# A change to a kernel

A Trainium2 kernel in raw Bass. Each change is traced through the code before it is run; then its result is given, and at the end why.

## The inputs

From the reference program:

~~~python
D_MODEL = 1024
BATCH = 1
SEQ = 256
DEPTH = 1
DEC_BATCH = 1
DEC_SEQ = 1024
PAST_LEN = 512
GRID_W = 64
EPS = 1e-6
H_A = 8
DK = 128
DV = 128
CONV_W = 5
CHUNK = 64
S5_W = 1024
S5_P = 16
S5_G = S5_W // S5_P
S5_N = 64
D_FF = -(-8 * D_MODEL // (3 * 256)) * 256
QKV_DIM = 2 * H_A * DK + H_A * DV
Z_DIM = H_A * DV
IN_DIM = QKV_DIM + Z_DIM + 4 * H_A + S5_W + 2 * D_MODEL
kernel_name = 'bidir_deltanet_s5_prefix_dit_step'
~~~

The reference program's inputs, by name, type and shape:

~~~text
x_prompt: float32 [1, 256, 1024]
x_sample: float32 [1, 1024, 1024]
c: float32 [1, 1024]
state_delta: float32 [1, 1, 2, 8, 128, 128]
state_s5_re: float32 [1, 1, 2, 64, 64]
state_s5_im: float32 [1, 1, 2, 64, 64]
c_ctx: float32 [1024]
w_ada: float32 [1, 1024, 6144]
b_ada: float32 [1, 6144]
norm1: float32 [1, 1024]
w_in: float32 [1, 1024, 7200]
conv_w: float32 [1, 5, 3072]
a_log: float32 [1, 2, 8]
dt_bias: float32 [1, 2, 8]
dn_norm: float32 [1, 128]
w_br_a: float32 [1, 1024, 1024]
s5_a_re: float32 [1, 2, 64, 64]
s5_a_im: float32 [1, 2, 64, 64]
s5_log_dt: float32 [1, 2, 64]
s5_b_re: float32 [1, 2, 64, 64, 16]
s5_b_im: float32 [1, 2, 64, 64, 16]
s5_c_re: float32 [1, 2, 64, 16, 64]
s5_c_im: float32 [1, 2, 64, 16, 64]
s5_d: float32 [1, 64, 16]
w_glu: float32 [1, 1024, 1024]
b_glu: float32 [1, 1024]
w_br_b: float32 [1, 1024, 1024]
w_out: float32 [1, 1024, 1024]
norm2: float32 [1, 1024]
w_gu: float32 [1, 1024, 5632]
w_down: float32 [1, 2816, 1024]
norm_f: float32 [1024]
~~~

## The kernel

This version passes the check below. Parts that the changes do not touch are left out, as marked.

~~~python
from contextlib import ExitStack
import numpy as np
import concourse.bass as bass
from concourse import mybir
F32 = mybir.dt.float32
BF16 = mybir.dt.bfloat16
ALU = mybir.AluOpType
ACT = mybir.ActivationFunctionType
P = 128
D = 1024
KT = D // P
NS, NP_ = 1024, 256
T = NS + NP_
CHUNKS = ((0, 512), (512, 512), (1024, 256))
SEGS = ((0, NS, 0), (NS, NP_, 1))
GRID_W = 64
# ... lines 17 to 21 left out
NPACK = NC_S + NC_P
# ... lines 23 to 34 left out
LEVELS = 6
# ... lines 36 to 43 left out
def constants():
# ... lines 45 to 50 left out
    rows = np.concatenate([np.sin(r), np.cos(r)], 0).astype(np.float32)
# ... lines 52 to 75 left out
    K = Names()
    K.nc, K.i, K.o, K.c = nc, ins, outs, consts
    def sb(name, shape, dt=F32, stack=ctx):
        return stack.enter_context(nc.sbuf_tensor(name, list(shape), dt))
    def ps(name, shape, stack):
        return stack.enter_context(nc.psum_tensor(name, list(shape), F32))
    K.phase_sems = []
    def sem(name):
        K.phase_sems.append(nc.alloc_semaphore(name=name))
        return K.phase_sems[-1]
    K.sb, K.ps, K.sem = sb, ps, sem
    K.hn = sb("hn", [P, 2, KT, T], BF16)
    K.w_raw = sb("w_raw", [P, 2, KT, P])
    K.w_pair = sb("w_pair", [P, 2, 2, KT, P], BF16)
    K.ident = sb("ident", [P, P])
    K.ones = sb("ones", [P, P])
    K.eps = sb("eps", [P, 1])
    K.mod = sb("mod", [P, 6 * KT, 2])
    K.vec = sb("vec", [P, 7 * KT + 1])
    K.conv_w = sb("conv_w_t", [P, CONV_W * 3 * H])
    K.norm_g = [K.vec[:, j * KT:(j + 1) * KT] for j in (2, 3, 4)]
    K.b_glu = K.vec[:, 5 * KT:6 * KT]
    K.s5_d = K.vec[:, 6 * KT:7 * KT]
    K.dn_norm = K.vec[:, 7 * KT:7 * KT + 1]
    K.mul1 = sb("mul1", [P, KT, 2])
    K.mul2 = sb("mul2", [P, KT, 2])
    K.w_loaded = [sem("w_loaded_0"), sem("w_loaded_1")]
    K.w_high = sem("w_high")
    K.w_low = sem("w_low")
    K.tile_done = sem("tile_done")
    K.tile_read = [sem("tile_read_0"), sem("tile_read_1")]
    K.pulse = sem("pulse")
    K.scratch_x = nc.dram_tensor("scratch_x", [P, KT, T], F32, kind="Internal").ap()
    K.scratch_o = nc.dram_tensor("scratch_o", [H, P, 2, T], BF16, kind="Internal").ap()
    K.scratch_u = nc.dram_tensor("scratch_u", [KT, P, L5, NC5], F32, kind="Internal").ap()
    K.scratch_y = nc.dram_tensor("scratch_y", [KT, P, L5, NC5], F32, kind="Internal").ap()
    K.q = 0
# ... lines 113 to 118 left out
def load_tile(K, sync, q, slot, src, kt=KT):
# ... lines 120 to 122 left out
def split_high(K, act, q, slot, kt=KT):
# ... lines 124 to 126 left out
def split_low(K, pool, q, slot, kt=KT):
# ... lines 128 to 131 left out
def multiply_part(K, pe, slot, out, x, first, n, kt=KT):
    for i in range(first, first + n):
        k, (w, a), (c0, cn) = i // 9, PASSES[i // 3 % 3], CHUNKS[i % 3]
        mm = pe.matmul(out[:, c0:c0 + cn], K.w_pair[:, slot, w, k, :], x[:, a, k, c0:c0 + cn],
                       start=i < 3, stop=i >= 9 * kt - 3)
    if first + n == 9 * kt:
        mm.then_inc(K.tile_done, 1)
def multiply_tile(K, pe, q, slot, out, x, kt=KT):
# ... lines 140 to 161 left out
    for slot in range(2):
# ... lines 163 to 165 left out
    for slot in range(2):
        split_low(K, pool, q, slot, kt)
def stream(K, block, loops, following, before=None):
# ... lines 169 to 173 left out
        for (name, n, q), after in zip(loops, order):
# ... lines 175 to 180 left out
        for (name, n, q), after in zip(loops, order):
# ... lines 182 to 185 left out
def phase_input(K):
    nc = K.nc
    with ExitStack() as outer, ExitStack() as st:
# ... lines 189 to 194 left out
        bias = K.sb("b_ada_rows", [2, 6 * D], stack=st)
# ... lines 196 to 200 left out
        tr = K.ps("tr", [P, 2, 512], st)
# ... lines 202 to 207 left out
        NT = T // P
        with nc.Block() as block:
            @block.sync
            def _(sync):
# ... lines 212 to 221 left out
                for half in range(2):
                    for k in range(KT):
# ... lines 224 to 226 left out
                        sync.dma_start(w[:, n % 2, :], K.i["w_ada"][0, k * P:(k + 1) * P, half * HALF:(half + 1) * HALF]).then_inc(s_w[n % 2], 16)
            @block.gpsimd
            def _(pool):
                pool.memset(K.ones[:, :], 1.0).then_inc(s_ones, 1)
                pool.memset(K.eps[:, :], EPS).then_inc(s_ones, 1)
                for c in range(2):
                    pool.dma_start(bias[c:c + 1, :], K.i["b_ada"]).then_inc(s_bias, 16)
                for s, n in ((K.w_low, 2), (K.tile_done, 2), (K.tile_read[0], 1), (K.tile_read[1], 1)):
                    pool.sem_inc(s, n)
# ... lines 236 to 240 left out
                pool.wait_ge(s_trr, 2 * NT)
# ... lines 242 to 244 left out
            def _(pe):
# ... lines 246 to 248 left out
                pe.transpose(tr[:, 1, 0:CONV_W * 3 * H], crow[:, :], K.ident[0:120, 0:120]).then_inc(s_vt, 1)
# ... lines 250 to 272 left out
                pe.wait_ge(s_trr, 2 * NT)
# ... lines 274 to 283 left out
            def _(dve):
                dve.wait_ge(s_vt, 1)
                dve.tensor_copy(K.vec[:, :], tr[:, 0, 0:7 * KT + 1])
                dve.tensor_copy(K.conv_w[:, :], tr[:, 1, 0:CONV_W * 3 * H]).then_inc(s_vec, 1)
                dve.wait_ge(s_pc, 32)
                for t in range(NT):
                    for half in range(2):
                        n = 2 * t + half
                        dve.wait_ge(s_tr, n + 1)
                        dst = x[:, half * 4:half * 4 + 4, t * P:(t + 1) * P]
                        src = tr[:, n % 2, :]
                        if t < NS // P:
                            dst = dst.rearrange("p k (r c) -> p k r c", c=GRID_W)
                            src = src.rearrange("p (k r c) -> p k r c", k=4, c=GRID_W)
                            rows = P // GRID_W
# ... lines 299 to 305 left out
                        else:
                            dve.tensor_copy(dst, src.rearrange("p (k c) -> p k c", k=4)).then_inc(s_trr, 1)
                dve.wait_ge(s_bias, 32)
                for half in range(2):
                    dve.wait_ge(s_modk, KT * (half + 1))
                    for j in range(6):
                        c = half * HALF + j * 512
                        dve.tensor_tensor(row[:, c:c + 512], acc[0:2, j, :], bias[:, c:c + 512], ALU.add).then_inc(s_modrow, 1)
                dve.wait_ge(s_modt, 1)
                dve.tensor_copy(K.mod[:, :, :], tr[:, 0, 0:12 * KT].rearrange("p (j c) -> p j c", c=2)).then_inc(s_modc, 1)
# ... lines 316 to 320 left out
                for m, j in ((K.mul1, 0), (K.mul2, 1)):
                    for c in range(2):
                        dve.tensor_tensor(m[:, :, c], m[:, :, c], K.norm_g[j], ALU.add)
        st.close()
        norm_modulate(K, outer, x, K.mul1, 0, "n1")
def rstd_stages(K, st, x, name):
    sq = K.sb(name + "_sq", [P, 2, T], stack=st)
    ss = K.ps(name + "_ss", [P, 1536], st)
    rstd = K.sb(name + "_rstd", [P, T], stack=st)
    s_sq, s_k, s_r = K.sem(name + "_squared"), K.sem(name + "_summed"), K.sem(name + "_rstd_done")
    def act_part(act):
# ... lines 332 to 336 left out
        act.activation(rstd[:, :], ss[:, 0:T], ACT.Ln, scale=1.0 / D, bias=K.eps[:, :])
        act.drain()
        act.activation(rstd[:, :], rstd[:, :], ACT.Exp, scale=-0.5).then_inc(s_r, 1)
# ... lines 340 to 343 left out
                mm = pe.matmul(ss[:, c0:c0 + cn], K.ones[:, :], sq[:, k % 2, c0:c0 + cn], start=k == 0, stop=k == KT - 1)
            mm.then_inc(s_k, 1)
    return act_part, pe_part, rstd, s_r
# ... lines 347 to 358 stand in the diff
        def _(pe):
# ... lines 360 to 377 stand in the diff
    K.beta = K.sb("beta", [P, H, NPACK], stack=outer)
    K.neg_beta = K.sb("neg_beta", [P, H, NPACK], stack=outer)
    K.cum = K.sb("cum", [P, H, NPACK], stack=outer)
    K.gamma = K.sb("gamma", [P, H, NPACK], stack=outer)
    K.to_end = K.sb("to_end", [P, H, NPACK], stack=outer)
    K.carry = K.sb("carry", [P, 2, H, NPACK], stack=outer)
    with ExitStack() as st:
# ... lines 385 to 400 left out
        s_in, s_par, s_z, s_wh, s_wl = (K.sem("ba_" + n) for n in ("in", "par", "zeroed", "high", "low"))
# ... lines 402 to 405 left out
        with K.nc.Block() as block:
# ... lines 407 to 449 left out
            def _(act):
                act.wait_ge(s_in, 32)
                act.wait_ge(s_z, 2)
                for j in range(2):
                    for d, r in rows:
                        act.activation(wp[:, j, 0, :, r:r + H], w[:, :, 2 * H * j + H * d:2 * H * j + H * (d + 1)], ACT.Copy).then_inc(s_wh, 1)
# ... lines 456 to 471 left out
                act.activation(e_row[:, :], e_row[:, :], ACT.Ln, bias=K.ones[0:64, 0:1]).then_inc(s_act, 1)
# ... lines 473 to 479 left out
            def _(dve):
                dve.wait_ge(s_par, 64)
                dve.wait_ge(s_mm, 2)
                dve.tensor_scalar(s_row[:, :], pa[0:64, 0:T], par[:, 0:1], None, ALU.add).then_inc(s_dve, 2)
# ... lines 484 to 491 left out
                for d, r in rows:
# ... lines 493 to 505 left out
                for out, src in ((K.beta, pb), (K.cum, pa)):
                    v = src[:, 0:T].rearrange("p (t r) -> p r t", r=64)
                    for d, r in rows:
# ... lines 509 to 512 left out
                dve.wait_ge(s_tr, 3)
                g = pb[:, 0:T].rearrange("p (r t) -> p r t", t=NPACK)
                for d, r in rows:
# ... lines 516 to 522 stand in the diff
    nc = K.nc
    with ExitStack() as st:
        N = PADW - CONV_W + 1
# ... lines 526 to 531 left out
        uv, wk = vi, xi
# ... lines 533 to 553 left out
        gemm_out = bank[:, D_RING + S_RING:8, :].rearrange("p b c -> p (b c)")
# ... lines 555 to 572 left out
        s.dt = K.sem("h_dt")
        s.dtb = K.sem("h_dtb")
        s.mt = K.sem("h_mt")
# ... lines 576 to 582 stand in the diff
        s.o_sum = K.sem("h_o_sum")
        s.o_sq = K.sem("h_o_sq")
        s.o_rstd = K.sem("h_o_rstd")
# ... lines 586 to 595 left out
        SEG = ((0, NC_S, 0, 0), (NC_S, NC_P, NS, NS + CONV_W - 1))
        toks = lambda x, t0, n: x[:, t0:t0 + n * C].rearrange("p (t c) -> p t c", c=C)
        grp = lambda g: slice(4 * g, 4 * g + 4)
        NG = NPACK // 4
        class Ring:
            def __init__(self, full, free, first, size, uses):
                self.full, self.free, self.first, self.size, self.uses = full, free, first, size, uses
            def bank(self, n):
                return bank[:, self.first + n % self.size, :]
            def to_write(self, pe, h, n):
                pe.wait_ge(self.free, h * self.uses + n + 1)
                return self.bank(n)
            def to_read(self, eng, h, n):
                eng.wait_ge(self.full, h * self.uses + n + 1)
                return self.bank(n)
        rd = Ring(s.full_d, s.free_d, 0, D_RING, D_USES)
# ... lines 612 to 621 stand in the diff
            s_q[i], n = n, n + 1
            if i in TURN_AFTER:
                s_ot[TURN_AFTER[i]], n = n, n + 1
# ... lines 625 to 631 stand in the diff
            @block.sync
            def _(sync):
                for dst, name in ((level[:, :, :], "level"), (level0_t[:, :], "level0_t"), (seen[:, :], "seen")):
                    sync.dma_start(dst, K.c[name]).then_inc(s.consts, 16)
# ... lines 636 to 638 left out
                def inputs(h):
                    sync.wait_ge(s.head_end, 4 * h + 4)
                    sync.wait_ge(s.s_store, 32 * h + 32)
                    sync.sem_inc(K.pulse, 1)
# ... lines 643 to 653 left out
            def _(pool):
# ... lines 655 to 657 left out
                pool.sem_inc(s.free_d, D_RING)
                pool.sem_inc(s.free_s, S_RING)
                pool.sem_inc(s.head_end, 4)
                def zeros_around():
                    for a in (0, 2 + NS, 2 * CONV_W - 4 + NS + NP_ + 0):
                        n = 4 if a == 2 + NS else 2
# ... lines 664 to 669 left out
                def head(h, following):
                    pool.wait_ge(s.head_end, 4 * h + 4)
                    pool.wait_ge(s.s_store, 32 * h + 32)
                    pool.sem_inc(K.pulse, 1)
                    pool.memset(state[:, 1, :, :], 0.0).then_inc(s.state_zero, 1)
                    pool.wait_ge(s.dt, h + 1)
# ... lines 676 to 682 stand in the diff
                    else:
                        low_pair(K, pool, q0 + 2 * H, "u")
                    pool.sem_inc(s.head_end, 1)
# ... lines 686 to 691 left out
            def _(pe):
# ... lines 693 to 695 left out
                assert PART * POINTS == 9 * KT
                def tile_part(h, t, first, n):
# ... lines 698 to 701 left out
                    multiply_part(K, pe, slot, gemm_out, K.hn, first, n)
# ... lines 703 to 706 left out
                def head(h, following):
                    pe.wait_ge(s.head_end, 4 * h + 4)
                    n = S_SS
                    for j in range(2):
                        pe.wait_ge(s.squared, 2 * h + j + 1)
                        for c0, cn in ((0, 512), (512, 512), (1024, PADW - 1024 - CONV_W + 1)):
                            b = rs.to_write(pe, h, n)
                            pe.matmul(b[:, 0:cn], K.ones[:, :], sq[:, j, c0:c0 + cn], start=True, stop=True).then_inc(rs.full, 1)
                            n += 1
                    pe.wait_ge(s.pick_in, 16 * (h + 1))
                    for j, (t0, tn) in enumerate(((0, 8), (8, 8), (16, 4))):
                        b = rd.to_write(pe, h, D_DT + j)
                        pe.matmul(b[:, 0:tn * C], pick_h[:, :], K.cum_row[:, t0:t0 + tn, :], start=True, stop=True).then_inc(rd.full, 1)
                    pe.wait_ge(s.turned_packs, 3 * h + 2)
                    for g in range(NG):
                        for j, rhs in enumerate((kp, qp)):
# ... lines 723 to 725 left out
                            mm.then_inc(rd.full, 1)
                    for g in range(NG):
                        pe.wait_ge(s.mt, NG * h + g + 1)
# ... lines 729 to 731 left out
                        mm.then_inc(rd.full, 1)
                    pe.wait_ge(s.turned_packs, 3 * h + 3)
                    for l in range(1, LEVELS):
                        for j, src in enumerate((kp, vt)):
                            b = quad(rs.to_write(pe, h, S_KT + 2 * (l - 1) + j))
                            for t in range(4):
                                mm = pe.transpose(b[:, t, :], src[:, 4 * (l - 1) + t, :], K.ident[:, :])
                            mm.then_inc(rs.full, 1)
                        n = D_LEVEL[l]
                        for g in range(NG):
                            pe.wait_ge(s.inv, NG * (LEVELS * h + l - 1) + g + 1)
                            b = quad(rd.to_write(pe, h, n))
# ... lines 744 to 746 left out
                            mm.then_inc(rd.full, 1)
                        for g in range(NG):
                            pe.wait_ge(s.vmask, NG * ((LEVELS - 1) * h + l - 1) + g + 1)
                            if l < LEVELS - 1:
                                b = quad(rd.to_write(pe, h, n))
# ... lines 752 to 754 left out
                                mm.then_inc(rd.full, 1)
                            b = quad(rd.to_write(pe, h, n))
                            n += 1
                            for t in range(4):
                                mm = pe.matmul(b[:, t, :], vi[:, 4 * g + t, :], xti[:, 4 * g + t, :], start=True, stop=True)
                            mm.then_inc(rd.full, 1)
# ... lines 761 to 780 stand in the diff
                        if i == 0:
                            pe.wait_ge(rd.free, h * D_USES + D_SCAN + 3)
                        b = rd.bank(D_SCAN + 3 * i)
                        for d in range(2):
                            mm = pe.matmul(b[64 * d:64 * d + 64, 0:P], wk[:, t, 64 * d:64 * d + 64], state[:, q, d, :], start=True, stop=True)
                        mm.then_inc(rd.full, 1)
                        b = rs.to_write(pe, h, s_q[i])
                        for d in range(2):
                            mm = pe.matmul(b[64 * d:64 * d + 64, 0:P], qp[:, t, 64 * d:64 * d + 64], state[:, q, d, :], start=True, stop=True)
                        mm.then_inc(rs.full, 1)
# ... lines 791 to 795 left out
                        b = rd.bank(D_SCAN + 3 * i + 1)
                        pe.matmul(b[:, 0:2 * P], kd[:, t, :], u[:, i % 2, :, :].rearrange("p d c -> p (d c)"), start=True, stop=True).then_inc(rd.full, 1)
                        if i:
                            pe.wait_ge(s.o_add, NPACK * h + i)
                        b = rd.bank(D_SCAN + 3 * i + 2)
                        pe.matmul(b[:, 0:P], at[:, t, :], u[:, i % 2, 0, :], start=True, stop=False)
                        pe.matmul(b[:, 0:P], at[:, t, :], u[:, i % 2, 1, :], start=False, stop=True).then_inc(rd.full, 1)
                        if following:
                            next_head(h, i, 1)
                        if i in TURN_AFTER:
                            g = TURN_AFTER[i]
                            pe.wait_ge(s.o_add, NPACK * h + i + (i == NPACK - 1))
                            b = quad(rs.to_write(pe, h, s_ot[g]))
                            for j in range(4):
                                mm = pe.transpose(b[:, j, :], op[:, 4 * g + j, :], K.ident[:, :])
                            mm.then_inc(rs.full, 1)
                    pe.wait_ge(s.o_sq, h + 1)
# ... lines 813 to 819 stand in the diff
                with pe.Fori(0, H - 1) as h:
                    head(h, True)
                head(H - 1, False)
            @block.scalar
            def _(act):
                def high_part(h, t):
                    split_high(K, act, q0 + 2 * h + t // 2, t % 2)
                def copy_raw(h, t):
                    wait_tile(K, act, q0 + 2 * h + t // 2, t % 2)
                    for a, n, _ in SEGS:
                        b = a if t == 3 else 2 + a + (4 if a else 0)
                        i = act.activation(raw[t][:, b:b + n], gemm_out[:, a:a + n], ACT.Copy)
# ... lines 832 to 835 left out
                def head(h, following):
# ... lines 837 to 849 left out
                    for j in range(2):
                        for m, (c0, cn) in enumerate(((0, 512), (512, 512), (1024, PADW - 4 - 1024))):
                            b = rs.to_read(act, h, S_SS + 3 * j + m)
                            act.activation(os_[:, j, c0:c0 + cn], b[:, 0:cn], ACT.Ln, bias=K.eps[:, :]).then_inc(rs.free, 1)
                        act.drain()
                        act.activation(os_[:, j, 0:PADW - 4], os_[:, j, 0:PADW - 4], ACT.Exp, scale=-0.5).then_inc(s.inv_norm, 1)
                    act.wait_ge(s.dt_log, h + 1)
                    act.activation(dt[:, :, :], dt[:, :, :], ACT.Exp).then_inc(s.dt, 1)
                    for j, x in enumerate((kp, qp)):
                        act.wait_ge(s.packed, 2 * h + j + 1)
                        for t0, tn, _, _ in SEG:
                            i = act.activation(x[:, t0:t0 + tn, C:P], x[:, t0:t0 + tn, 0:C][:, ::-1], ACT.Copy)
                        i.then_inc(s.turned_packs, 1)
                    act.drain().then_inc(s.turned_packs, 1)
                    for g in range(NG):
                        b = quad(rs.to_read(act, h, S_KT + 2 * g))
                        for t in range(4):
                            act.activation(gk[:, 4 * g + t, :], b[:, t, :], ACT.Copy, scale=hs[:, 3, 4 * g + t:4 * g + t + 1])
                        for t in range(4):
                            i = act.activation(kd[:, 4 * g + t, :], b[:, t, :], ACT.Copy, scale=hs[:, 4, 4 * g + t:4 * g + t + 1])
                        i.then_inc(rs.free, 1)
                        b = rs.to_read(act, h, S_KT + 2 * g + 1)
                        act.activation(vt[:, grp(g), :], quad(b), ACT.Copy).then_inc(rs.free, 1)
                        act.drain().then_inc(s.tok_v, 1)
# ... lines 874 to 886 stand in the diff
                            act.wait_ge(s.o_add, NPACK * h + i - 1)
                        act.activation(tq[:, i % 2, :], b[:, 0:P], ACT.Copy, scale=hs[:, 3, t:t + 1]).then_inc(rs.free, 1)
                        if following and i % 5 == 4:
# ... lines 890 to 897 left out
                        b = quad(rs.to_read(act, h, s_ot[g]))
# ... lines 899 to 903 left out
                        act.activation(f[:, grp(g), :], b[:, :, 0:C], ACT.Copy)
                        act.activation(r[:, first - 3:first + 1, :][:, ::-1], b[:, :, C:P], ACT.Copy).then_inc(rs.free, 1)
                    act.wait_ge(s.state_new, (h + 1) * NPACK)
                    for d in range(2):
                        act.dma_start(K.o["new_state_delta"][0, 0, d][bass.ds(h, 1)].rearrange("o k v -> (o k) v"), state[:, 1, d, :]).then_inc(s.s_store, 16)
                    act.wait_ge(s.o_sum, h + 1)
                    act.activation(sq[:, 0, 0:T], os_[:, 0, 0:T], ACT.Square).then_inc(s.o_sq, 1)
# ... lines 911 to 916 stand in the diff
                    act.wait_ge(s.o_store, 16 * h + 16)
                    act.activation(opair[:, 0, :], os_[:, 0, 0:T], ACT.Copy).then_inc(s.o_high, 1)
                    act.wait_ge(s.o_low, h + 1)
                    act.wait_ge(s.o_high, h + 1)
# ... lines 921 to 923 left out
                act.sem_inc(s.o_store, 16)
                act.sem_inc(s.s_store, 32)
# ... lines 926 to 939 left out
            def _(dve):
# ... lines 941 to 955 left out
                def head(h, following):
# ... lines 957 to 962 left out
                    for j, (t0, tn) in enumerate(((0, 8), (8, 8), (16, 4))):
                        b = rd.to_read(dve, h, D_DT + j)[:, 0:tn * C].rearrange("p (t c) -> p t c", c=C)
                        dve.tensor_tensor(dt[:, t0:t0 + tn, :], b, hs[:, 2, t0:t0 + tn].unsqueeze(2).to_broadcast([P, tn, C]), ALU.subtract).then_inc(rd.free, 1)
# ... lines 966 to 974 left out
                    for g in range(NG):
                        for j, (out, f) in enumerate(((mt, dtb), (at, dt))):
                            b = quad(rd.to_read(dve, h, D_KK + 2 * g + j))
                            for d in range(2):
                                r = slice(64 * d, 64 * d + 64)
                                i = dve.tensor_tensor(out[r, grp(g), 64 * d:64 * d + 64], b[r, :, 64 * d:64 * d + 64], f[r, grp(g), :], ALU.mult)
                            i.then_inc(rd.free, 1)
                        dve.drain().then_inc(s.mt, 1)
                    ident4 = K.ident[:, :].unsqueeze(1).to_broadcast([P, 4, P])
                    for g in range(NG):
                        b = quad(rd.to_read(dve, h, D_INV0 + g))
                        dve.tensor_tensor(xi[:, grp(g), :], b, level[:, 0, :].unsqueeze(1).to_broadcast([P, 4, P]), ALU.mult).then_inc(rd.free, 1)
                        dve.tensor_tensor(xti[:, grp(g), :], mt[:, grp(g), :], level0_t[:, :].unsqueeze(1).to_broadcast([P, 4, P]), ALU.mult)
                        dve.drain()
                        dve.tensor_tensor(xi[:, grp(g), :], ident4, xi[:, grp(g), :], ALU.subtract)
                        dve.tensor_tensor(xti[:, grp(g), :], ident4, xti[:, grp(g), :], ALU.subtract).then_inc(s.inv, 1)
                    for l in range(1, LEVELS):
                        n = D_LEVEL[l]
                        for g in range(NG):
                            b = quad(rd.to_read(dve, h, n))
                            n += 1
                            dve.tensor_tensor(vi[:, grp(g), :], b, level[:, l, :].unsqueeze(1).to_broadcast([P, 4, P]), ALU.mult).then_inc(rd.free, 1)
                            dve.drain().then_inc(s.vmask, 1)
                        for g in range(NG):
                            for x in (xi, xti) if l < LEVELS - 1 else (xti,):
                                b = quad(rd.to_read(dve, h, n))
                                n += 1
                                dve.tensor_tensor(x[:, grp(g), :], x[:, grp(g), :], b, ALU.subtract).then_inc(rd.free, 1)
# ... lines 1003 to 1011 stand in the diff
                            dve.scalar_tensor_tensor(out=u[r, i % 2, d, :], in0=b[r, 0:P], scalar=hs[r, 1, t:t + 1], in1=uv[r, t, :],
                                                     op0=ALU.mult, op1=ALU.add).then_inc(s.u if d else s.dx, 1)
                        b = rd.to_read(dve, h, D_SCAN + 3 * i + 1)
                        for d in range(2):
                            dve.scalar_tensor_tensor(out=state[:, q, d, :], in0=state[:, q, d, :], scalar=hc[:, d, t:t + 1], in1=b[:, d * P:(d + 1) * P],
                                                     op0=ALU.mult, op1=ALU.add).then_inc(s.state_new if d else s.dx, 1)
                        b = rd.to_read(dve, h, D_SCAN + 3 * i + 2)
                        dve.wait_ge(rs.free, S_USES * h + s_q[i] + 1 + S_RING)
                        dve.tensor_tensor(op[:, t, :], tq[:, i % 2, :], b[:, 0:P], ALU.add).then_inc(s.o_add, 1)
# ... lines 1021 to 1027 stand in the diff
                    dve.tensor_tensor(os_[:, 0, 0:T], os_[:, 0, 0:T], os_[:, 1, 0:T], ALU.mult)
                    dve.drain()
                    dve.scalar_tensor_tensor(out=os_[:, 0, 0:T], in0=os_[:, 0, 0:T], scalar=K.dn_norm, in1=zs[:, :],
# ... lines 1031 to 1033 left out
                    dve.tensor_tensor(opair[:, 1, :], os_[:, 0, 0:T], opair[:, 0, :], ALU.subtract).then_inc(s.o_low, 1)
# ... lines 1035 to 1045 left out
def phase_branch_a(K, mg, opairs, ys):
    q0 = K.q
    K.q += KT
    with ExitStack() as st:
# ... lines 1050 to 1056 left out
        s_in, s_v, s_g, s_hi, s_lo = (K.sem("glu_" + n) for n in ("in", "sum", "gelu", "high", "low"))
        with K.nc.Block() as block:
            @block.sync
            def _(sync):
                def load_y(j):
                    sync.wait_ge(s_g, j + 1)
                    sync.sem_inc(K.pulse, 1)
                    for dst, src in ((y, K.scratch_y), (u, K.scratch_u)):
                        sync.dma_start(dst[:, :, :], src[bass.ds(j, 1)].rearrange("o p t c -> (o p) t c")).then_inc(s_in, 16)
# ... lines 1066 to 1085 left out
            def _(act):
                act.sem_inc(s_g, 1)
                with act.Fori(0, KT) as j:
# ... lines 1089 to 1093 left out
                    act.wait_ge(s_lo, j + 1)
                    act.activation(g[:, :].rearrange("p (c t) -> p t c", t=L5), y[:, :, :], ACT.Gelu_apprx_tanh).then_inc(s_g, 1)
                    act.wait_ge(s_g, j + 2)
                    act.activation(one(ys[:, 0, :, :], j), g[:, :], ACT.Copy).then_inc(s_hi, 1)
                    split_high(K, act, q0 + j + 1, 1)
            @block.vector
            def _(dve):
                dve.sem_inc(s_mg, 1)
                dve.sem_inc(s_lo, 1)
                with dve.Fori(0, KT) as j:
                    dve.wait_ge(s_in, 32 * j + 32)
                    dve.scalar_tensor_tensor(out=y[:, :, :], in0=u[:, :, :], scalar=K.s5_d[:, bass.ds(j, 1)], in1=y[:, :, :],
                                             op0=ALU.mult, op1=ALU.add).then_inc(s_v, 1)
                    dve.wait_ge(s_hi, j + 1)
                    dve.tensor_tensor(one(ys[:, 1, :, :], j), g[:, :], one(ys[:, 0, :, :], j), ALU.subtract).then_inc(s_lo, 1)
# ... lines 1109 to 1112 left out
                    dve.sem_inc(K.tile_read[1], 1)
def phase_s5(K):
# ... lines 1115 to 1119 left out
    with ExitStack() as st:
# ... lines 1121 to 1131 left out
        with ExitStack() as s2:
# ... lines 1133 to 1135 left out
            tr = g("s5_tr", [P, 5, 2, G_S5])
# ... lines 1137 to 1145 left out
            s_nat, s_b, s_c = K.sem("s5p_nat"), K.sem("s5p_b"), K.sem("s5p_c")
            s_bm, s_bt = K.sem("s5p_b_turned"), K.sem("s5p_b_read")
            s_dt, s_xy, s_t, s_red, s_trig, s_dve, s_ct, s_ce = (K.sem("s5p_" + n) for n in ("dt", "xy", "turned", "reduced", "trig", "dve", "c_turned", "c_read"))
            dgn = lambda a: a.rearrange("d g n -> (d g) n")
            W = lambda j: w[:, j, :, :]
            def parameters(sync):
# ... lines 1152 to 1161 left out
                for j, (x, y) in enumerate((("s5_c_re", "s5_c_im"), ("s5_c_im", "s5_c_re"))):
                    for u, name in enumerate((x, y)):
                        sync.dma_start(cn[j][:, :, u, :], K.i[name][0].rearrange("d (k g) p n -> (g p) (d k) n", g=8)).then_inc(s_c, 16)
            with nc.Block() as block:
                stream(K, block, [("u", KT // 2, q0)], "branch_a", before=parameters)
                @block.tensor
                def _(pe):
# ... lines 1169 to 1172 left out
                    mm.then_inc(s_t, 1)
# ... lines 1174 to 1178 left out
                    for j in range(2):
                        rows = bn[j][:, :, :].rearrange("q u (n p) -> q p (u n)", p=P_S5)
# ... lines 1181 to 1187 left out
                    pe.wait_ge(s_c, 64)
# ... lines 1189 to 1198 left out
                def _(act):
                    def u_pair(j):
                        for slot in range(2):
                            act.wait_ge(s_st[slot], 16 * j + 16)
                            wait_tile(K, act, q0 + j, slot)
                            act.activation(u[:, slot, :, :], out[slot][:, 0:T].rearrange("p (c t) -> p t c", t=L5), ACT.Copy).then_inc(K.tile_read[slot], 1)
# ... lines 1205 to 1207 left out
                    for slot in range(2):
                        act.sem_inc(s_st[slot], 16)
# ... lines 1210 to 1217 left out
                    act.activation(W(3), W(6), ACT.Sin, scale=0.5).then_inc(s_trig, 1)
                    u_pair(0)
                    for i in range(16):
# ... lines 1221 to 1225 left out
                        act.activation(c1[64:P, d, gs, :], v(64, 0), ACT.Copy, scale=-1.0).then_inc(s_ce, 1)
                        act.wait_ge(s_ct, 2 * i + 2)
                        act.activation(c2[:, d, gs, :], bank[:, 7, 0:P].rearrange("p (g c) -> p g c", c=P_S5), ACT.Copy, scale=-1.0).then_inc(s_ce, 1)
# ... lines 1229 to 1233 left out
                def _(dve):
# ... lines 1235 to 1254 left out
                    for j in range(5):
                        dst = tr[:, j, :, :] if j < 4 else h0[:, :, :]
# ... lines 1257 to 1372 left out
        with nc.Block() as block:
# ... lines 1374 to 1509 left out
            def _(dve):
# ... lines 1511 to 1570 left out
                dve.sem_inc(s.pq, 2)
# ... lines 1572 to 1586 left out
def phase_branch_b(K, mg, ys, ys2):
# ... lines 1588 to 1590 left out
    with ExitStack() as st:
# ... lines 1592 to 1594 left out
        s_sg, s_y, s_hi, s_lo, s_t, s_mg = (K.sem("b_" + n) for n in ("sig", "y", "high", "low", "prod", "mg"))
        with K.nc.Block() as block:
            stream(K, block, [("glu", KT // 2, q0), ("branch_b", KT, q1)], "out")
            @block.tensor
            def _(pe):
# ... lines 1600 to 1602 left out
                pe.wait_ge(s_lo, KT + 1)
# ... lines 1604 to 1607 left out
            def _(act):
                act.sem_inc(s_hi, 1)
                with act.Fori(0, KT // 2) as j:
                    for slot in range(2):
                        act.wait_ge(s_y, 2 * j + 1)
                        wait_tile(K, act, q0 + j, slot)
                        act.activation(sg[:, slot, :], out[slot][:, 0:T], ACT.Sigmoid,
                                       bias=K.b_glu[:, bass.ds(2 * j + slot, 1)]).then_inc(K.tile_read[slot], 1)
                        split_high(K, act, q0 + j + 1, slot)
                    for slot in range(2):
                        act.wait_ge(s_y, 2 * j + slot + 2)
                        act.activation(one(ys2[:, 0, :, :], 2 * j + slot), y[:, slot, :], ACT.Copy).then_inc(s_hi, 1)
                with act.Fori(0, KT) as j:
                    act.wait_ge(s_t, j + 1)
# ... lines 1622 to 1626 left out
                    act.activation(one(ys[:, 0, :, :], j), one(mg, j), ACT.Copy).then_inc(s_hi, 1)
                    split_high(K, act, q1 + j + 1, 1)
            @block.vector
            def _(dve):
                for s in (s_y, s_lo, s_t):
                    dve.sem_inc(s, 1)
                with dve.Fori(0, KT // 2) as j:
                    for slot in range(2):
                        k = 2 * j + slot
                        if slot == 0:
                            dve.wait_ge(s_lo, 2 * j + 1)
                        dve.wait_ge(s_hi, 2 * j + 1)
# ... lines 1639 to 1642 left out
                    for slot in range(2):
                        k = 2 * j + slot
                        dve.wait_ge(s_y, k + 2)
                        dve.wait_ge(s_hi, k + 2)
                        dve.tensor_tensor(one(ys2[:, 1, :, :], k), y[:, slot, :], one(ys2[:, 0, :, :], k), ALU.subtract).then_inc(s_lo, 1)
                with dve.Fori(0, KT) as j:
                    wait_tile(K, dve, q1 + j, 1)
                    dve.wait_ge(K.tile_read[0], q1 + j + 2)
                    dve.tensor_tensor(y[:, 0, :], out[1][:, 0:T], sg[:, 0, :], ALU.mult).then_inc(s_t, 1)
                    dve.wait_ge(s_t, j + 2)
                    dve.sem_inc(K.tile_read[1], 1)
                    dve.tensor_tensor(one(mg, j), one(mg, j), y[:, 0, :], ALU.add).then_inc(s_mg, 1)
                    dve.wait_ge(s_hi, j + KT + 2)
# ... lines 1656 to 1688 left out
def phase_mlp(K, x, acts):
# ... lines 1690 to 1694 left out
    K.q = q
    with ExitStack() as st:
# ... lines 1697 to 1699 left out
        s_a, s_hi, s_lo, s_x = (K.sem("m_" + n) for n in ("act", "high", "low", "x"))
        with K.nc.Block() as block:
            stream(K, block, [(("gate_up_%d", "down_%d")[i % 2] % (i // 2), n, q) for i, (n, q) in enumerate(loops)], None)
            @block.tensor
            def _(pe):
                for i, (f0, n) in enumerate(parts):
# ... lines 1706 to 1708 left out
                    pe.wait_ge(s_lo, f0 + n)
# ... lines 1710 to 1713 left out
            def _(act):
                for i, (f0, n) in enumerate(parts):
                    with act.Fori(0, n) as j:
# ... lines 1717 to 1722 left out
                        act.activation(one(acts[i % 2][:, 0, :, :], j), a[:, :], ACT.Copy).then_inc(s_hi, 1)
# ... lines 1724 to 1728 left out
            def _(dve):
                dve.sem_inc(s_a, 1)
                for i, (f0, n) in enumerate(parts):
                    with dve.Fori(0, n) as j:
# ... lines 1733 to 1737 left out
                        dve.sem_inc(K.tile_read[1], 1)
                        dve.wait_ge(s_hi, f0 + j + 1)
                        dve.tensor_tensor(one(acts[i % 2][:, 1, :, :], j), a[:, :], one(acts[i % 2][:, 0, :, :], j), ALU.subtract).then_inc(s_lo, 1)
                        dve.wait_ge(s_lo, f0 + j + 1)
                    dve.drain()
                    with dve.Fori(0, KT // 2) as j:
                        for slot in range(2):
                            add_product(K, dve, loops[2 * i + 1][1] + j, 2 * j + slot, slot, out[slot], x, 5, None)
# ... lines 1746 to 1791 stand in the diff
        phase_input(K)
        end_phase(K)
        with ExitStack() as st:
# ... lines 1795 to 1812 left out
OUTS = [((1, NP_, D), "y_prompt"), ((1, NS, D), "y_sample"), ((1, 1, 2, H, DK, DK), "new_state_delta"),
# ... lines 1814 to 1829 left out
~~~

## The check

Each version is built for the chip and then run in the instruction-level simulator with its race detector on. The run must end, and the outputs must be finite and agree with the reference within bounds. A version can fail by a data race, a semaphore race, a deadlock, NaN or inf, wrong values, a read of memory that it has not written, or a refusal by the build. The simulator fills memory that was never written with NaN and refuses most reads of bytes that still belong to an earlier tile.

## Change 1, to the kernel above

~~~diff
--- before.py
+++ after.py
@@ -347,12 +347,17 @@
 def norm_modulate(K, st, x, mul, shift, name):
     t = K.sb(name + "_t", [P, 2, T], stack=st)
     act_part, pe_part, rstd, s_r = rstd_stages(K, st, x, name)
-    s_h, s_hi, s_lo = K.sem(name + "_hn"), K.sem(name + "_high"), K.sem(name + "_low")
+    s_t, s_h, s_hi, s_lo = (K.sem(name + n) for n in ("_scaled", "_hn", "_high", "_low"))
     with K.nc.Block() as block:
         @block.scalar
         def _(act):
             act_part(act)
             for k in range(KT):
+                act.wait_ge(s_t, k + 1)
+                for a, n, c in SEGS:
+                    i = act.activation(t[:, k % 2, a:a + n], t[:, k % 2, a:a + n], ACT.Identity,
+                                       scale=mul[:, k, c:c + 1], bias=K.mod[:, shift * KT + k, c:c + 1])
+                i.then_inc(s_h, 1)
                 act.wait_ge(s_h, k + 1)
                 act.activation(K.hn[:, 0, k, :], t[:, k % 2, :], ACT.Copy).then_inc(s_hi, 1)
         @block.tensor
@@ -360,18 +365,17 @@
             pe_part(pe)
         @block.vector
         def _(dve):
+            def low(k):
+                dve.wait_ge(s_hi, k + 1)
+                dve.tensor_tensor(K.hn[:, 1, k, :], t[:, k % 2, :], K.hn[:, 0, k, :], ALU.subtract).then_inc(s_lo, 1)
             dve.wait_ge(s_r, 1)
             for k in range(KT):
-                dve.tensor_tensor(t[:, k % 2, :], x[:, k, :], rstd[:, :], ALU.mult)
-                dve.drain()
-                for a, n, c in SEGS:
-                    i = dve.tensor_scalar(t[:, k % 2, a:a + n], t[:, k % 2, a:a + n], mul[:, k, c:c + 1],
-                                          K.mod[:, shift * KT + k, c:c + 1], ALU.mult, ALU.add)
-                i.then_inc(s_h, 1)
-                dve.wait_ge(s_h, k + 1)
-                dve.wait_ge(s_hi, k + 1)
-                dve.tensor_tensor(K.hn[:, 1, k, :], t[:, k % 2, :], K.hn[:, 0, k, :], ALU.subtract).then_inc(s_lo, 1)
-                dve.wait_ge(s_lo, k + 1)
+                if k >= 2:
+                    dve.wait_ge(s_lo, k - 1)
+                dve.tensor_tensor(t[:, k % 2, :], x[:, k, :], rstd[:, :], ALU.mult).then_inc(s_t, 1)
+                if k:
+                    low(k - 1)
+            low(KT - 1)
 def phase_decays(K, outer):
     rows = ((0, 0), (1, 32))
     K.cum_row = K.sb("cum_row", [64, NPACK, C], stack=outer)
@@ -516,7 +520,7 @@
                     i = dve.tensor_tensor(tmp[64 * d:64 * d + 64, :, :], g[64 * d:64 * d + 64, r:r + H, :], K.cum[64 * d:64 * d + 64, :, :], ALU.subtract)
                 i.then_inc(s_dve, 1)
 D_RING, S_RING = 3, 2
-D_USES, S_USES = 150, 54
+D_USES, S_USES = 153, 50
 STEPS = [t for p in zip(range(NC_P), range(NC_S, NPACK)) for t in p] + list(range(NC_P, NC_S))
 SEQ_END = {NC_S - 1, NPACK - 1}
 def phase_heads(K, outer):
@@ -576,7 +580,8 @@
         s.inv = K.sem("h_inv")
         s.vmask = K.sem("h_vmask")
         s.tok_v = K.sem("h_tok_v")
-        s.wkt = K.sem("h_wkt")
+        s.uv = K.sem("h_uv")
+        s.wk = K.sem("h_wk")
         s.u = K.sem("h_u")
         s.state_new = K.sem("h_state_new")
         s.o_add = K.sem("h_o_add")
@@ -612,10 +617,11 @@
         rs = Ring(s.full_s, s.free_s, D_RING, S_RING, S_USES)
         D_DT, D_KK, D_INV0 = 0, 3, 3 + 2 * NG
         D_LEVEL = [None] + [D_INV0 + NG + 3 * NG * (l - 1) for l in range(1, LEVELS)]
-        D_SCAN = D_LEVEL[LEVELS - 1] + 2 * NG
+        D_WK = D_LEVEL[LEVELS - 1] + 2 * NG
+        D_SCAN = D_WK + NG
         D_PAD = D_USES - D_SCAN - 3 * NPACK
         assert D_RING == 3 and 0 <= D_PAD < D_RING and D_USES % D_RING == 0 and S_USES % S_RING == 0
-        S_SS, S_KT, S_UV, S_Q = 0, 6, 6 + 2 * NG, 6 + 4 * NG
+        S_SS, S_KT, S_UV, S_Q = 0, 6, 6 + 2 * NG, 6 + 3 * NG
         TURN_AFTER = {8: 0, 9: 4, 12: 1, 16: 2, NPACK - 1: 3}
         s_q, s_ot, n = {}, {}, S_Q
         for i in range(NPACK):
@@ -625,7 +631,8 @@
         for i, g in TURN_AFTER.items():
             assert all(t in STEPS[:i + (i == NPACK - 1)] for t in range(4 * g, 4 * g + 4))
         S_RMS = n
-        assert S_RMS + 3 == S_USES
+        S_PAD = S_USES - S_RMS - 3
+        assert 0 <= S_PAD < S_RING
         assert NG == LEVELS - 1
         quad = lambda b: b[:, :].rearrange("p (t c) -> p t c", c=P)
         with nc.Block() as block:
@@ -676,7 +683,7 @@
                     pool.tensor_tensor(dtb[:, :, :], dt[:, :, :], hs[:, 0, :].unsqueeze(2).to_broadcast([P, NPACK, C]), ALU.mult).then_inc(s.dtb, 1)
                     if following:
                         low_parts(h + 1, (0, 1))
-                        pool.wait_ge(s.wkt, NG * (h + 1))
+                        pool.wait_ge(s.uv, NG * (h + 1))
                         pool.sem_inc(K.pulse, 1)
                         zeros_around()
                         low_parts(h + 1, (2, 3))
@@ -761,20 +768,21 @@
                     for g in range(NG):
                         pe.wait_ge(s.inv, NG * (LEVELS * h + LEVELS - 1) + g + 1)
                         pe.wait_ge(s.tok_v, NG * h + g + 1)
-                        b = quad(rs.to_write(pe, h, S_UV + 2 * g))
+                        b = quad(rs.to_write(pe, h, S_UV + g))
                         for t in range(4):
                             mm = pe.matmul(b[:, t, :], xti[:, 4 * g + t, :], vt[:, 4 * g + t, :], start=True, stop=True)
                         mm.then_inc(rs.full, 1)
-                        b = quad(rs.to_write(pe, h, S_UV + 2 * g + 1))
+                        b = quad(rd.to_write(pe, h, D_WK + g))
                         for t in range(4):
                             mm = pe.matmul(b[:, t, :], gk[:, 4 * g + t, :], xti[:, 4 * g + t, :], start=True, stop=True)
-                        mm.then_inc(rs.full, 1)
+                        mm.then_inc(rd.full, 1)
                     pe.wait_ge(s.state_in, 32 * (h + 1))
                     pe.wait_ge(s.state_zero, h + 1)
                     done = {}
                     for i, t in enumerate(STEPS):
                         q = int(t >= NC_S)
-                        pe.wait_ge(s.wkt, NG * h + t // 4 + 1)
+                        pe.wait_ge(s.uv, NG * h + t // 4 + 1)
+                        pe.wait_ge(s.wk, NG * h + t // 4 + 1)
                         if q in done:
                             pe.wait_ge(s.state_new, NPACK * h + done[q] + 1)
                         done[q] = i
@@ -813,7 +821,9 @@
                     for j, (c0, cn) in enumerate(CHUNKS):
                         b = rs.to_write(pe, h, S_RMS + j)
                         pe.matmul(b[:, 0:cn], K.ones[:, :], sq[:, 0, c0:c0 + cn], start=True, stop=True).then_inc(rs.full, 1)
-                    pe.sem_inc(rd.full, D_PAD)
+                    for ring, n in ((rd, D_PAD), (rs, S_PAD)):
+                        if n:
+                            pe.sem_inc(ring.full, n)
                     pe.drain().then_inc(s.head_end, 1)
                 for t in range(4):
                     tile_part(0, t, 0, 9 * KT)
@@ -874,13 +884,11 @@
                     high_part(h + 1, 0)
                     high_part(h + 1, 1)
                     for g in range(NG):
-                        b = quad(rs.to_read(act, h, S_UV + 2 * g))
+                        b = quad(rs.to_read(act, h, S_UV + g))
                         for t in range(4):
                             i = act.activation(uv[:, 4 * g + t, :], b[:, t, :], ACT.Copy, scale=hs[:, 0, 4 * g + t:4 * g + t + 1])
                         i.then_inc(rs.free, 1)
-                        b = rs.to_read(act, h, S_UV + 2 * g + 1)
-                        act.activation(wk[:, grp(g), :], quad(b), ACT.Copy).then_inc(rs.free, 1)
-                        act.drain().then_inc(s.wkt, 1)
+                        act.drain().then_inc(s.uv, 1)
                     for i, t in enumerate(STEPS):
                         b = rs.to_read(act, h, s_q[i])
                         if i >= 2:
@@ -911,6 +919,8 @@
                     for m, (c0, cn) in enumerate(CHUNKS):
                         b = rs.to_read(act, h, S_RMS + m)
                         act.activation(os_[:, 1, c0:c0 + cn], b[:, 0:cn], ACT.Ln, scale=1.0 / DK, bias=K.eps[:, :]).then_inc(rs.free, 1)
+                    if S_PAD:
+                        act.sem_inc(rs.free, S_PAD)
                     act.drain()
                     act.activation(os_[:, 1, 0:T], os_[:, 1, 0:T], ACT.Exp, scale=-0.5).then_inc(s.o_rstd, 1)
                     act.wait_ge(s.o_fin, h + 1)
@@ -1003,9 +1013,13 @@
                             dve.drain().then_inc(s.inv, 1)
                     if following:
                         conv_weights(h + 1)
+                    for g in range(NG):
+                        b = rd.to_read(dve, h, D_WK + g)
+                        dve.tensor_copy(wk[:, grp(g), :], quad(b)).then_inc(rd.free, 1)
+                        dve.drain().then_inc(s.wk, 1)
                     for i, t in enumerate(STEPS):
                         q = int(t >= NC_S)
-                        dve.wait_ge(s.wkt, NG * h + t // 4 + 1)
+                        dve.wait_ge(s.uv, NG * h + t // 4 + 1)
                         b = rd.to_read(dve, h, D_SCAN + 3 * i)
                         for d in range(2):
                             r = slice(64 * d, 64 * d + 64)
@@ -1021,7 +1035,8 @@
                         dve.drain().then_inc(rd.free, 3)
                         if following and i >= NPACK - 3 * CONV_W:
                             conv_tap(h + 1, *divmod(i - (NPACK - 3 * CONV_W), CONV_W))
-                    dve.sem_inc(rd.free, D_PAD)
+                    if D_PAD:
+                        dve.sem_inc(rd.free, D_PAD)
                     dve.wait_ge(rs.free, S_USES * h + S_RMS + S_RING)
                     dve.tensor_tensor(os_[:, 0, 0:T], os_[:, 0, 0:T], os_[:, 1, 0:T], ALU.add).then_inc(s.o_sum, 1)
                     dve.wait_ge(s.o_rstd, h + 1)
@@ -1746,46 +1761,52 @@
 def phase_final(K, x):
     with ExitStack() as st:
         act_part, pe_part, rstd, s_r = rstd_stages(K, st, x, "nf")
-        rows = K.sb("out_rows", [P, 2, D], stack=st)
+        NT = T // P
+        rows = K.sb("out_rows", [P, 2, 2, 512], stack=st)
         tr = K.ps("out_tr", [P, 4, 512], st)
-        s_n, s_t, s_c, s_out = K.sem("nf_scaled"), K.sem("nf_turned"), K.sem("nf_copied"), [K.sem("nf_out_0"), K.sem("nf_out_1")]
-        NT = T // P
+        s_n, s_t = K.sem("nf_scaled"), K.sem("nf_turned")
+        s_c = [K.sem("nf_copied_0"), K.sem("nf_copied_1")]
+        s_out = [[K.sem(f"nf_out_{half}_{slot}") for slot in range(2)] for half in range(2)]
         with K.nc.Block() as block:
+            def copy_out(eng, copy, half):
+                for t in range(NT):
+                    if t >= 2:
+                        eng.wait_ge(s_out[half][t % 2], 16 * (t // 2))
+                    eng.wait_ge(s_t, half * NT + t + 1)
+                    copy(rows[:, half, t % 2, :], tr[:, (half * NT + t) % 4, :]).then_inc(s_c[half], 1)
             @block.scalar
             def _(act):
                 act_part(act)
+                copy_out(act, lambda o, i: act.activation(o, i, ACT.Copy), 0)
             @block.vector
             def _(dve):
                 dve.wait_ge(s_r, 1)
                 for k in range(KT):
                     dve.scalar_tensor_tensor(out=x[:, k, :], in0=x[:, k, :], scalar=K.norm_g[2][:, k:k + 1], in1=rstd[:, :],
                                              op0=ALU.mult, op1=ALU.mult).then_inc(s_n, 1)
-                for t in range(NT):
-                    if t >= 2:
-                        dve.wait_ge(s_out[t % 2], 16 * (t // 2))
-                    for half in range(2):
-                        dve.wait_ge(s_t, 2 * t + half + 1)
-                        dve.tensor_copy(rows[:, t % 2, half * 512:(half + 1) * 512], tr[:, (2 * t + half) % 4, :]).then_inc(s_c, 1)
+                copy_out(dve, dve.tensor_copy, 1)
             @block.tensor
             def _(pe):
                 pe_part(pe)
-                pe.wait_ge(s_n, KT)
-                for t in range(NT):
-                    for half in range(2):
-                        n = 2 * t + half
+                for half in range(2):
+                    pe.wait_ge(s_n, KT // 2 * (half + 1))
+                    for t in range(NT):
+                        n = half * NT + t
                         if n >= 4:
-                            pe.wait_ge(s_c, n - 3)
+                            pe.wait_ge(s_c[(n - 4) // NT], (n - 4) % NT + 1)
                         for k in range(4):
                             mm = pe.transpose(tr[:, n % 4, k * P:(k + 1) * P], x[:, half * 4 + k, t * P:(t + 1) * P], K.ident[:, :])
                         mm.then_inc(s_t, 1)
             @block.sync
             def _(sync):
-                for t in range(NT):
-                    sync.wait_ge(s_c, 2 * t + 2)
-                    dst = K.o["y_sample"][0, t * P:(t + 1) * P] if t < NS // P else K.o["y_prompt"][0, t * P - NS:(t + 1) * P - NS]
-                    sync.dma_start(dst, rows[:, t % 2, :]).then_inc(s_out[t % 2], 16)
-                for slot in range(2):
-                    sync.wait_ge(s_out[slot], 16 * (NT // 2))
+                for half in range(2):
+                    for t in range(NT):
+                        sync.wait_ge(s_c[half], t + 1)
+                        dst = K.o["y_sample"][0, t * P:(t + 1) * P] if t < NS // P else K.o["y_prompt"][0, t * P - NS:(t + 1) * P - NS]
+                        sync.dma_start(dst[:, half * 512:(half + 1) * 512], rows[:, half, t % 2, :]).then_inc(s_out[half][t % 2], 16)
+                for half in range(2):
+                    for slot in range(2):
+                        sync.wait_ge(s_out[half][slot], 16 * (NT // 2))
 def build(nc, ins, outs, consts):
     with ExitStack() as ctx:
         K = setup(nc, ins, outs, consts, ctx)
~~~

### Trace

**Step 1, the hunks.**
- `norm_modulate`: the scale/shift moves from Vector to Scalar, in place in `t`; `s_t` is new; `low(k)` is delayed by one trip.
- Constants: `D_USES` 150→153, `S_USES` 54→50.
- `s.wkt` splits into `s.uv` (Scalar) and `s.wk` (Vector).
- Ring layout: `D_WK` is new, `S_UV` takes NG uses, `S_PAD` is new.
- Pool's wait before `zeros_around()` becomes `s.uv`.
- `phase_heads`: PE puts the wk product in ring `rd` and the scan waits on both semaphores; the end of the head pads each ring's `full` semaphore only where its pad (`D_PAD`, `S_PAD`) is not 0.
- Scalar copies only uv and pads `rs.free`; Vector copies wk and guards its `D_PAD` increment.
- `phase_final`: loops run half by half; Scalar copies half 0, Vector half 1; `s_c` and `s_out` are split.

**Step 2, `norm_modulate`.** k=0: Vector writes `t` slot 0, `s_t`=1. Scalar waits 1, runs the SEGS pieces, `s_h`=1, waits on it, copies to `hn`, `s_hi`=1. k=1: Vector writes slot 1, then `low(0)` waits `s_hi`≥1, giving `s_lo`=1. Can k=2 overwrite slot 0 early? `dve.wait_ge(s_lo, k - 1)` is 1, met by `low(0)`, which itself followed Scalar's read. k=7 waits 6, met by `low(5)`, issued at k=6. `low(7)` comes after the loop. There is no cycle. Scale and bias are fp32 `[P,1]` operands, which ACTIVATE takes.

**Step 3, cross-block order.** `mul1` is written by Vector in the previous block without a semaphore and now read by Scalar; the last `s_lo` is not waited on. Both rest on the block boundary. The Trainium skill does not say what a block's end does. The printed code hands `x` over such a boundary from `add_product(..., None)` to the next phase, which suggests real ordering, but the body of that helper is left out. A small residue stays.

**Step 4, ring `rd` counts.** NPACK=20, NG=5, LEVELS=6. `D_INV0`=13, `D_LEVEL[1]`=18, `D_LEVEL[5]`=78, `D_WK`=88, `D_SCAN`=93, and 93+60=153, so `D_PAD`=0. 153 is a multiple of 3. The scan's entry wait is 153h+96; with 3 initial credits that means 93 frees, including the five wk reads. Steps free 3 each, giving 153 per head. The counts agree.

**Step 5, the wk move.** `uv, wk = vi, xi`. Does Vector overwrite `xi` while PE still reads it? Its copy waits for `rd.full` of use 88+g, produced after every level matmul on PE, whose matmuls complete in order. PE's scan reads `wk` only after `pe.wait_ge(s.wk, ...)`, raised by a drain after the copy. PE at g=3 needs use 88 freed; Vector gets there after `conv_weights(h + 1)`, whose body is left out. No printed line makes a cycle.

**Step 6, Pool's wait.** At g=4 the order is UV matmuls, then WK matmuls reading `gk` and `xti`. `s.uv` = 5(h+1) shows the UV bank was copied, not that the WK matmuls ended; `s.wkt` used to show both. Does `zeros_around` write over `gk` or `xti`? The layout of `raw` is left out, so this remains a possible data race, undecided.

**Step 7, ring `rs` counts.** `S_SS`=0..5, `S_KT`=6..15, `S_UV`=16..20, `S_Q`=21. Twenty q uses and five output turns give `S_RMS`=46; uses 46, 47, 48 are RMS; `S_PAD`=50-46-3=1. 50 is even. Vector's wait `S_USES * h + s_q[i] + 1 + S_RING` still counts the right free. The sums close; the place of the pad increment is a separate matter.

**Step 8, the pad on `rs.full`.** PE at the end of head 0 issues
`pe.matmul(... sq[:, 0, c0:c0 + cn] ...).then_inc(rs.full, 1)` three times, then `pe.sem_inc(ring.full, n)` with ring `rs`, n=1. Before them, `rs.full`=46.

Scalar's read of use 48 is `rs.to_read(act, h, S_RMS + m)`, m=2: `eng.wait_ge(self.full, h * self.uses + n + 1)`, which is ≥49 for h=0.

The intended increments are uses 0..48, 49 of them. Can the pad stand in for the last? The Trainium skill's PSUM page says that sequencer-only instructions, semaphore operations among them, wait only for earlier instructions to be dispatched, not to complete. So after matmul 47 ends (`rs.full`=48), the pad can raise it to 49 while matmul 48 still streams. Scalar's Ln then reads bank 3+48%2=3 while PE writes it.

Does anything hold the pad back? Between the third matmul and the pad there is no wait and no drain; `pe.drain().then_inc(s.head_end, 1)` comes after. Is `sem_inc` itself ordered behind completion? The printed code elsewhere places a wait first: `dve.wait_ge(s_t, j + 2)` and then `dve.sem_inc(K.tile_read[1], 1)`. That fits an increment without completion order. The dispatch of matmul 48 needs only use 46 freed, so it does not hold the pad either.

**Step 9, the old pad compared.** `rd.full` was padded by 2 at this same place. Vector's last `rd` read of the head precedes `s.o_sum`, and PE had waited on `s.o_sq`, which follows it, so no `rd` wait of the head was still open. With `rs` the wait for use 48 is open. The resemblance does not close step 8.

**Step 10, the pad on `rs.free`.** `act.sem_inc(rs.free, S_PAD)` can run before the third Ln ends. Who waits near that value? PE's wait for use 48 needs count 49 (use 46 read), and Scalar issues its pad only after the wait for use 48's fullness. The next head's use 0 needs 51, but PE first waits `s.head_end` 4h+8, which includes Scalar's end of head; that increment's line is left out. No fault is shown here.

**Step 11, `phase_final`.** n runs 0..19 over 4 banks; n=4 waits `s_c[0]`≥1, n=13 waits `s_c[0]`≥10, n=14 waits `s_c[1]`≥1. PE waits `s_n`≥4 for half 0 and 8 for half 1, matching the x slices read. Copies at t=2 wait 16 in `s_out[half][0]`; each slot ends at 80=16·5. PSUM is 3+4 banks. `rows` keeps its 8 KiB. Closed.

**Step 12, weighing.** The clearest fault is the pad on `rs.full`: Scalar's wait for RMS use 48 can be met either by matmul 48 or by the unordered `pe.sem_inc`, in the first head already. The bank race behind it is a consequence of that ambiguous wait. Step 6's possible data race would come earlier, but rests on unseen layout. The forecast is a semaphore race.

Verdict before the run: it fails with a semaphore race (chance of passing: 16 in 100).

### Result

The version produced NaN or inf.

~~~text
NonfiniteError: dt.float32@bank_set+2048:[[4096, 128], [1, 512]]_acted has 24329 nan elements, 37.12310791015625%
~~~

## Trying a fix

Step 8 found the `rs.full` pad fault. Offset 2048 in rows of 4096 is bank 4: 512-column RMS use 47, bank 3+47%2. The pad plus matmul 46 satisfies its wait of 48, so Ln likely reads use 45's signed values. Drain before both pads, including step 10's.

~~~diff
--- before.py
+++ after.py
@@ -824,5 +824,5 @@
                     for ring, n in ((rd, D_PAD), (rs, S_PAD)):
                         if n:
-                            pe.sem_inc(ring.full, n)
+                            pe.drain().then_inc(ring.full, n)
                     pe.drain().then_inc(s.head_end, 1)
                 for t in range(4):
@@ -921,5 +921,5 @@
                         act.activation(os_[:, 1, c0:c0 + cn], b[:, 0:cn], ACT.Ln, scale=1.0 / DK, bias=K.eps[:, :]).then_inc(rs.free, 1)
                     if S_PAD:
-                        act.sem_inc(rs.free, S_PAD)
+                        act.drain().then_inc(rs.free, S_PAD)
                     act.drain()
                     act.activation(os_[:, 1, 0:T], os_[:, 1, 0:T], ACT.Exp, scale=-0.5).then_inc(s.o_rstd, 1)
~~~

Each pad now follows the increments of all earlier matmuls or Ln reads, so no RMS wait can count it in place of a real use. Totals stay 50 per head, no buffer grows, and neither drain waits for another engine. The remaining risk is the race of step 6, where Pool waits for `s.uv` alone before `zeros_around()`. Chance of passing: 80 in 100.

The patched version passed the check.

The run bears out the cause: the first hunk puts the pad on `rs.full` after all three RMS matmuls complete, and all else in the change stays. Both hunks were run together, and neither was tested alone. By step 10 the bare pad on `rs.free` already came after PE's wait for use 48, and `s.head_end` guards the next head, though Scalar's increment of it is left out, so the second hunk is not shown to be needed. The message by itself names only bank 4 and 512 columns, which the `ACT.Ln` reads of uses 1 and 3 fit too; that use 47 was the one read early follows from the counts. The patched version was not run on a chip.

## Why change 1 failed

By the Trainium skill's PSUM page, a sequencer-only increment waits for dispatch of earlier instructions, while a drain waits for completion. Before the change `S_RMS + 3 == S_USES` left ring `rs` without a pad, so each count on `rs.full` came from an engine instruction. A chip is exposed too: the page denies the ordering and makes simultaneous access to one bank and quadrant a `PSUM_COLLISION` (not run).

The trace in hindsight. Step 8 found the guilty line but began from "after matmul 47 ends (`rs.full`=48)" without checking it. Its own remark that dispatching matmul 48 "needs only use 46 freed" shows that 47 may still be in flight, so m=1 is exposed, one use before the m=2 it chose.

Step 12 then treated the early read as a mere consequence of an ambiguous wait and never asked what the bank held. `S_RMS`=46 and `TURN_AFTER` make the use before the RMS ones a transpose of `op`, and the reader is `ACT.Ln`, so a stale read can yield NaN as soon as it executes. The forecast of failure was right, but its kind, a semaphore race, was not what the check reported.

Steps 9 and 10 hold. Pool's `s.uv` wait of step 6 stands unchanged in the patched version, which passed the check; that settles nothing for the chip.

To carry over. When a change pads a ring's semaphore with a bare `sem_inc` after engine instructions that count on the same semaphore, check which waits are still open, and follow the earliest one to the bank's old contents and the function that reads them.
